# A change to a kernel

A Trainium2 kernel in Tile. Each change is traced through the code before it is run; then its result is given, and at the end why.

## The inputs

From the reference program:

~~~python
D_MODEL = 1024
BATCH = 1
SEQ = 256
DEPTH = 2
CHUNK = 64
N_MIXERS = 2
N_CONV_LAYERS = (DEPTH + 1) // 2
N_MLA_LAYERS = DEPTH // 2
D_FF = 2816
FFN_RES_WEIGHT = 0.5
CONV_WIDTH = 31
N_HEADS = 8
QK_NOPE = 128
QK_ROPE = 64
V_HEAD = 128
Q_LORA = 512
KV_LORA = 256
ROPE_THETA = 10000.0
Q_BLOCK = 128
RMS_EPS = 1e-6
POS_OFFSET_MAX = 65536
kernel_name = "hybrid_conformer_conv_mla_macaron"
_drawn_inputs = setup_inputs
def setup_inputs(seed: int = 0) -> dict:
    key = jax.random.key(seed)
    ks = jax.random.split(key, 24)
    f32 = jnp.float32
    def w(k, shape, fan_in):
        return jax.random.normal(k, shape, f32) * (fan_in ** -0.5)
    def gain(k, shape):
        return 1.0 + 0.02 * jax.random.normal(k, shape, f32)
    x = jax.random.normal(ks[0], (BATCH, SEQ, D_MODEL), f32)
    offset = jax.random.randint(ks[1], (BATCH, 1), 0, POS_OFFSET_MAX, dtype=jnp.int32)
    positions = offset + jnp.arange(SEQ, dtype=jnp.int32)[None, :]
    return {
        "x": x,
        "positions": positions,
        "ffn_norm1": gain(ks[2], (DEPTH, D_MODEL)),
        "ffn1_w1": w(ks[3], (DEPTH, D_MODEL, D_FF), D_MODEL),
        "ffn1_w3": w(ks[4], (DEPTH, D_MODEL, D_FF), D_MODEL),
        "ffn1_w2": w(ks[5], (DEPTH, D_FF, D_MODEL), D_FF),
        "mix_norm": gain(ks[6], (DEPTH, D_MODEL)),
        "ffn_norm2": gain(ks[7], (DEPTH, D_MODEL)),
        "ffn2_w1": w(ks[8], (DEPTH, D_MODEL, D_FF), D_MODEL),
        "ffn2_w3": w(ks[9], (DEPTH, D_MODEL, D_FF), D_MODEL),
        "ffn2_w2": w(ks[10], (DEPTH, D_FF, D_MODEL), D_FF),
        "conv_w_pw1": w(ks[11], (N_CONV_LAYERS, D_MODEL, 2 * D_MODEL), D_MODEL),
        "conv_w_dw": w(ks[12], (N_CONV_LAYERS, CONV_WIDTH, D_MODEL), CONV_WIDTH),
        "conv_norm": gain(ks[13], (N_CONV_LAYERS, D_MODEL)),
        "conv_w_pw2": w(ks[14], (N_CONV_LAYERS, D_MODEL, D_MODEL), D_MODEL),
        "mla_w_a": w(ks[15], (N_MLA_LAYERS, D_MODEL, Q_LORA + KV_LORA + QK_ROPE), D_MODEL),
        "mla_q_norm": gain(ks[16], (N_MLA_LAYERS, Q_LORA)),
        "mla_kv_norm": gain(ks[17], (N_MLA_LAYERS, KV_LORA)),
        "mla_w_uq": w(ks[18], (N_MLA_LAYERS, Q_LORA, N_HEADS, QK_NOPE + QK_ROPE), Q_LORA),
        "mla_w_ukv": w(ks[19], (N_MLA_LAYERS, KV_LORA, N_HEADS, QK_NOPE + V_HEAD), KV_LORA),
        "mla_w_o": w(ks[20], (N_MLA_LAYERS, N_HEADS * V_HEAD, D_MODEL), N_HEADS * V_HEAD),
        "final_norm": gain(ks[21], (D_MODEL,)),
    }
def setup_inputs(seed=0):
    import zlib
    import numpy as np
    out = dict(_drawn_inputs(seed))
    spreads = {}
    factors = {'ffn_norm1': 4.755,
     'mix_norm': 4.206,
     'ffn_norm2': 5.764,
     'conv_norm': 3.963,
     'mla_q_norm': 8.0,
     'mla_kv_norm': 8.0,
     'final_norm': 2.762}
    for name, (base, spread) in spreads.items():
        noise = np.random.default_rng([zlib.crc32(name.encode()), seed]).standard_normal(out[name].shape)
        drawn = base * np.exp(spread * noise) if base else spread * noise
        out[name] = __import__('jax').numpy.asarray(drawn.astype(out[name].dtype))
    for name, factor in factors.items():
        out[name] = (out[name] * factor).astype(out[name].dtype)
    return out
~~~

## The kernel

This version passes the check below. Parts that the changes do not touch are left out, as marked.

~~~python
import math
from contextlib import ExitStack
import numpy as np
import concourse.bass as bass
import concourse.tile as tile
from concourse import mybir
from concourse.masks import make_identity
from concourse._compat import with_exitstack
F32 = mybir.dt.float32
F32R = mybir.dt.float32r
BF16 = mybir.dt.bfloat16
I32 = mybir.dt.int32
AF = mybir.ActivationFunctionType
ALU = mybir.AluOpType
AX = mybir.AxisListType
P = 128
D = 1024
S = 256
NT = S // P
KT = D // P
DFF = 2816
NF = DFF // P
HB = 2048
CHUNK = 64
TAPS = 31
PAD = TAPS - 1
H = 8
NOPE = 128
ROPE = 64
VH = 128
QL = 512
KVL = 256
THETA = 10000.0
EPS = 1e-6
RAW_BUFS = 4
W_BUFS = 4
WARM = 23
PIECES = 2
BEHIND = 6
FAST = (0, 2, 4, 6, 8)
CONV_DVE = ((0, 0, 22, 0), (0, 0, 31, 1), (2, 0, 31, 2), (3, 22, 31, 2), (5, 0, 31, 2), (7, 0, 25, None))
CONV_POOL = ((0, 22, 31, 0), (1, 0, 31, 0), (1, 0, 31, 1), (3, 0, 22, 2), (6, 0, 25, None))
CONV_PE = ((6, 25, 31), (7, 25, 31))
CONV_FIRST = (0, 1)
CONV_LAST = (6, 7)
CONV_QUAD = 4
PH = 4
QO = 9
QT = S // PH
CONV_ORDER = (0, 2, 1, 3, 4, 5, 6, 7)
CONV_PLAIN = 4
SCALE = float((NOPE + ROPE) ** -0.5)
GCOL = {}
# ... lines 54 to 58 left out
NG = _n
def _parts(x, n, bits):
    out = []
    for _ in range(n):
        e = math.frexp(x)[1] - bits
        p = math.floor(x * 2.0 ** -e) * 2.0 ** e
        out.append(p)
        x -= p
    return out + [x]
@with_exitstack
def trunk(ctx: ExitStack, tc: tile.TileContext, x, xt, pos, invf, gains, gfin, wdw, wq,
          f1w13, f1w2, f2w13, f2w2, cw1, cw2, wa, wuq, wukv, wo, out):
    nc = tc.nc
    const = ctx.enter_context(tc.tile_pool(name="const", bufs=1))
    rawp = ctx.enter_context(tc.tile_pool(name="raw", bufs=RAW_BUFS))
    wp = ctx.enter_context(tc.tile_pool(name="w", bufs=W_BUFS))
    xp = ctx.enter_context(tc.tile_pool(name="x", bufs=1))
    tmp = ctx.enter_context(tc.tile_pool(name="tmp", bufs=2))
    small = ctx.enter_context(tc.tile_pool(name="small", bufs=4))
    dram = ctx.enter_context(tc.tile_pool(name="dram", bufs=1, space=bass.MemoryType.DRAM))
    ps = ctx.enter_context(tc.tile_pool(name="ps", bufs=1, space=bass.MemoryType.PSUM))
    n_uid = [0]
    def uid(s):
        n_uid[0] += 1
        return f"{s}_{n_uid[0]}"
    BANKS = {"A": 4, "B": 3, "C": 1}
    def bank(tag, name):
        return ps.tile([P, 512], F32, tag=tag, name=uid(name), bufs=BANKS[tag])
# ... lines 87 to 108 left out
    def order(ins, first):
        tc.add_manual_dep(ins.ins, first.name, mybir.DependencyInfo(
            mybir.DependencyClass.NoSync, mybir.DependencyReason.DATA), reason="order")
    def behind(ins):
        for first in ahead_of.get(ins.ins.engine, [])[-BEHIND:]:
            order(ins, first)
    def load(src, pieces=1):
        if isinstance(src, tuple) and src[0] == "fast":
            return load_fast(src[1])
        if isinstance(src, tuple):
            raw = rawp.tile([P, HB], F32, tag="raw", name=uid("raw"))
# ... lines 120 to 122 left out
        raw = rawp.tile([P, HB], F32, tag="raw", name=uid("raw"))
        hi = wp.tile([P, HB], F32R, tag="hi", name=uid("hi"))
        lo = wp.tile([P, HB], F32R, tag="lo", name=uid("lo"))
# ... lines 126 to 134 left out
    def load_fast(src):
        raw = rawp.tile([P, HB], F32, tag="raw", name=uid("raw"))
        sums = rawp.tile([P, HB], F32, tag="raw", name=uid("sums"))
# ... lines 138 to 144 left out
        for x, cols in ((raw, ((0, 512), (1024, 2048))), (sums, ((0, 1024), (1024, 2048)))):
            hi = wp.tile([P, HB], F32R, tag="hi", name=uid("hi"))
            lo = wp.tile([P, HB], F32R, tag="lo", name=uid("lo"))
# ... lines 148 to 152 left out
    def urgent(f):
        def g(*args, **kw):
            traced = nc.cur_bb.bb.instructions
            n = len(traced)
            with tc.high_priority():
                r = f(*args, **kw)
            last = {ins.engine: ins for ins in traced[n:]}
            for engine, ins in last.items():
                ahead_of.setdefault(engine, []).append(ins)
            return r
        return g
    def slots(b):
        return 2 if isinstance(blocks[b], tuple) and blocks[b][0] == "fast" else 1
    def load_ahead(ahead=W_BUFS - 2):
        b = n_used[0]
        while b < len(blocks) and slots(b) <= ahead:
            ahead -= slots(b)
            b += 1
        load_to(b)
    def load_to(last):
        while len(loaded) < last:
            loaded.append(load(blocks[len(loaded)], PIECES))
    def weights(n=1, more=True, ahead=W_BUFS - 2):
        out = []
        for _ in range(n):
            n_used[0] += 1
            if more:
                load_ahead(ahead)
            else:
                load_ahead(0)
            out.append(loaded[n_used[0] - 1])
        return out
    G = const.tile([P, NG], F32, name="G")
    h = [const.tile([P, D], F32, name=f"h{tb}") for tb in range(NT)]
    nc.scalar.dma_start(G, gains)
    xraw = rawp.tile([P, HB], F32, tag="raw", name="xraw")
    xk = xraw.rearrange("p (k t) -> p k t", t=S)
    nc.scalar.dma_start(xk[:, 1:2], xt[:, 1:2])
    first_raw = [rawp.tile([P, HB], F32, tag="raw", name=uid("raw")) for _ in range(2)]
    first_dma = []
    def fetch(to, src):
        dma = nc.sync.dma_start(to, src)
        if first_dma:
            order(dma, first_dma[-1].ins)
        first_dma.append(dma)
# ... lines 198 to 205 left out
    ident = const.tile([P, P], F32, name="ident")
    make_identity(nc, ident)
    neghalf = const.tile([P, 1], F32, name="neghalf")
    nc.gpsimd.memset(neghalf, -0.5)
    nc.scalar.activation(const.tile([P, 1], F32, name="silu"), neghalf, AF.Silu)
    still = const.tile([P, 256], BF16, name="still")
    nc.vector.memset(still, 0.0)
    def keep_warm(n, tag="C", after=None):
        b = bank(tag, "warm")
        for _ in range(n):
            mm = nc.tensor.matmul(b[:, :256], still[:, :P], still, start=True, stop=True)
            if after is not None:
                order(mm, after.ins)
    keep_warm(WARM)
    def mm3(o, ah, al, bh, bl, start, stop, after=()):
        mm = nc.tensor.matmul(o, ah, bl, start=start, stop=False)
        for a in after:
            order(mm, a.ins)
        nc.tensor.matmul(o, ah, bh, start=False, stop=False)
        return nc.tensor.matmul(o, al, bh, start=False, stop=stop)
    def some(o, kinds, ah, al, bh, bl, start, stop):
        for n, kind in enumerate(kinds):
            mm = nc.tensor.matmul(o, al if kind == "x" else ah, bl if kind == "l" else bh,
                                  start=start and n == 0, stop=stop and n == len(kinds) - 1)
        return mm
    def tbs(tb):
        return slice(tb * P, (tb + 1) * P)
    def rstd(src, n, name, scale_in=1.0):
        ss = small.tile([P, 2], F32, tag="ss", name=uid("ss"))
        for i in range(2):
            squares(ss, src, n, i, scale_in)
        return power(ss, n, name)
    def squares(ss, src, n, i, scale_in=1.0):
        nh = n // 2
        junk = tmp.tile([P, 512], F32, tag="s", name=uid("junk"))
        nc.scalar.activation(junk[:, :nh], src[:, i * nh:(i + 1) * nh], AF.Square, scale=scale_in,
                             accum_out=ss[:, i:i + 1])
    def power(ss, n, name):
        ms = small.tile([P, 2], F32, tag="ms", name=uid("ms"))
        nc.gpsimd.tensor_tensor(ms[:, 0:1], ss[:, 0:1], ss[:, 1:2], op=ALU.add)
        nc.gpsimd.tensor_scalar(ms[:, 1:2], ms[:, 0:1], 1.0 / n, EPS, op0=ALU.mult, op1=ALU.add)
        r = small.tile([P, 1], F32, tag="r", name=uid(name))
        nc.gpsimd.tensor_tensor(r, ms[:, 1:2], neghalf, op=ALU.pow)
        return r
    def transposed(src, q, n, after=(), turned=None):
        b = bank("B", "tp")
        for j in range(n):
            tp = nc.tensor.transpose(b[:, j * P:(j + 1) * P], src[:, (q + j) * P:(q + j + 1) * P], ident)
            if turned is not None:
                turned.append(tp)
            for a in after:
                order(tp, a.ins)
        return b
    @urgent
    def split_rows(src, q, n, gcol, dh, dl, tb, after=(), low_after=(), turned=None):
# ... lines 261 to 272 left out
    class Norm:
        def __init__(self, gname, half=False):
            self.col = GCOL[gname]
            self.half = half
            self.whole = False
            self.xh = xp.tile([P, KT, S], F32R, tag="Xh", name=uid("Xh"))
            self.xl = xp.tile([P, KT, S], F32R, tag="Xl", name=uid("Xl"))
            self.r = [None] * NT
            self.rh = [None] * NT
            self.turned = ()
            self.between = None
        def part(self, tb, q, after=(), low_after=()):
            split_rows(h[tb], 4 * q, 4, self.col, self.xh, self.xl, tb, after, low_after,
                       self.between if tb == 1 else None)
        @urgent
        def rms(self, tb):
            self.r[tb] = rstd(h[tb], D, "R")
            if self.half:
                r = small.tile([P, 1], F32, tag="rh", name=uid("rh"))
                nc.gpsimd.tensor_scalar(r, self.r[tb], 0.5, None, op0=ALU.mult)
                self.rh[tb] = r
        def early(self, i):
            if i == 1:
                self.part(0, 0)
            elif i == 2:
                self.part(0, 1)
                self.rms(0)
            elif i == 3:
                self.part(1, 0)
        def late(self):
            if not self.whole:
                self.part(1, 1)
                self.rms(1)
    @urgent
    def first_rows(X):
        act_last = dve_last = None
        for i in range(2):
            loaded.append((wp.tile([P, HB], F32R, tag="hi", name=uid("hi")),
                           wp.tile([P, HB], F32R, tag="lo", name=uid("lo"))))
# ... lines 312 to 331 left out
    class Plain:
        def __init__(self, gname, act):
            self.col = GCOL[gname]
            self.x = xp.tile([P, KT, S], F32, tag="Xh", name=uid("Xp"))
            self.ss = [small.tile([P, 2], F32, tag="ss", name=uid("ss")) for _ in range(NT)]
            self.turned = []
            self.dg = [xp.tile([P, P], F32, tag=f"dR{tb}", name=uid("dR")) for tb in range(NT)]
        @urgent
        def half(self, tb, i):
            squares(self.ss[tb], h[tb], D, i)
            if tb == 0 and i == 1:
                nc.scalar.activation(small.tile([P, 1], F32, tag="silu", name="sigm"), self.ss[0][:, 1:], AF.Sigmoid)
        @urgent
        def diagonal(self, tb):
            r = power(self.ss[tb], D, "R")
            nc.vector.tensor_scalar(self.dg[tb], ident, r, None, op0=ALU.mult)
        @urgent
        def turn(self, tb, q, after=()):
# ... lines 350 to 363 left out
        def early(self, i):
            self.half(i // 2, i % 2)
            if i % 2 == 1:
                self.diagonal(i // 2)
            if i == 2:
                for q in range(2):
                    self.turn(0, q)
        def late(self, after):
            for q in range(2):
                self.turn(1, q, after)
    class Final:
        def __init__(self, act):
            self.act = act
            self.gf = act.tile([P, D], F32, tag="gf", name="gf")
            nc.sync.dma_start(self.gf, gfin.partition_broadcast(P))
            self.e = [None] * NT
            self.n = [0] * NT
            self.y = {}
        def piece(self, tb, c):
            n = c.stop - c.start
            t = self.act.tile([P, 512], F32, tag="hg", name=uid("hg"), bufs=4)
            q = small.tile([P, 1], F32, tag="fq", name=uid("fq"))
            junk = tmp.tile([P, 512], F32, tag="s", name=uid("junk"))
# ... lines 387 to 390 left out
            if self.n[tb] < D:
                e = small.tile([P, 1], F32, tag="fe", name=uid("fe"))
# ... lines 393 to 395 left out
            r = small.tile([P, 1], F32, tag="r", name=uid("R"))
            m = small.tile([P, 1], F32, tag="ms", name=uid("ms"))
# ... lines 398 to 406 left out
    class Rows:
        def __init__(self, zh, zl, nk, last=False, sh=None, sl=None):
            self.zh, self.zl, self.nk, self.last = zh, zl, nk, last
            self.sh, self.sl = sh, sl
            self.o = {(tb, d): bank("A", "o") for tb in range(NT) for d in range(2)}
            self.begun = set()
            self.early = max(i for i in range(nk // 2 - 2) if sh is None or i not in FAST)
        def begin(self, key):
            first = key not in self.begun
            self.begun.add(key)
            return first
        def mm(self, part, i, tb, d, o, key, f1, o0=0, o1=512, after=()):
            hi, lo = part
            for j in range(2):
                f = 2 * i + j
                c = slice(j * D + d * 512 + o0, j * D + d * 512 + o1)
                mm3(o, self.zh[:, f, tbs(tb)], self.zl[:, f, tbs(tb)], hi[:, c], lo[:, c], self.begin(key),
                    f == f1 - 1, after)
        def block(self, i):
            part, = weights(1, True, W_BUFS - 1)
            for tb in range(NT):
                for d in range(2):
                    apart = self.last and (tb, d) == (1, 1)
                    self.mm(part, i, tb, d, self.o[tb, d], (tb, d), 2 * self.early + 2 if apart else self.nk)
# ... lines 431 to 447 left out
        def fold(self):
            p1, q6, p5, q7 = self.p
            left, right = slice(0, 512), slice(512, D)
            s1, w, z = (tmp.tile([P, 512], F32, tag="s", name=uid("fold")) for _ in range(3))
            v, y = (tmp.tile([P, 512], F32, tag="g", name=uid("fold")) for _ in range(2))
# ... lines 453 to 461 left out
        def finish(self, make_next, act):
            nb = self.nk // 2
            parts = weights(2)
            def add(tb, c, o):
                nc.vector.tensor_add(h[tb][:, c], o, h[tb][:, c])
            if self.last:
# ... lines 468 to 485 left out
    def ffn(X, make_next, beside=lambda: None):
        with tc.tile_pool(name=uid("ffn"), bufs=1) as act:
            return ffn_in(act, X, make_next, beside)
    def ffn_in(act, X, make_next, beside):
        Gh = act.tile([P, NF, S], F32R, tag="Gh", name=uid("Gh"))
        Gl = act.tile([P, NF, S], F32R, tag="Gl", name=uid("Gl"))
        Sh = act.tile([P, 3 * len(FAST), P], F32R, tag="Sh", name=uid("Sh"))
        Sl = act.tile([P, 3 * len(FAST), P], F32R, tag="Sl", name=uid("Sl"))
        first = {}
        def split(dh, dl, x):
            nc.scalar.copy(dh, x)
            nc.vector.tensor_sub(dl, x, dh.bitcast(F32))
        def combine(i, b0, b1):
            n = FAST.index(i)
            sx = act.tile([P, 4, P], F32, tag="sx", name=uid("sx"))
            v = sx.rearrange("p s (i q) -> p s i q", q=32)
            sub = lambda o, a, b: nc.gpsimd.tensor_tensor(o, a, b, op=ALU.subtract)
            sub(v[:, 3], b1[:, 0], b1[:, 1])
            sub(v[:, 0], b0[:, 0], v[:, 3])
            sub(v[:, 1], b1[:, 0], b0[:, 0])
            sub(v[:, 2], b0[:, 1], v[:, 0])
            split(Sh[:, 3 * n:3 * n + 3, :], Sl[:, 3 * n:3 * n + 3, :], sx[:, :3, :])
            split(Gh[:, 2 * i, tbs(1)], Gl[:, 2 * i, tbs(1)], sx[:, 3, :])
        def turn(c, tb, w, g):
            n = w // P
            t = act.tile([P, 512], F32, tag="gt", name=uid("gt"), bufs=2)
            nc.vector.transpose(t[:, :w], g[:, :w].rearrange("p (t j q) -> p j t q", t=n, q=32))
            d = dram.tile([P, w], F32, tag="gd", name=uid("gd"), bufs=4)
# ... lines 514 to 516 left out
            b = act.tile([P, 512], F32, tag="gb", name=uid("gb"), bufs=3)
# ... lines 518 to 528 left out
        for c in range(6):
# ... lines 530 to 567 left out
            for tb in range(NT):
                s = tmp.tile([P, 512], F32, tag="s", name=uid("s"))
                nc.scalar.activation(s[:, :w], u[0, tb][:, :w], AF.Silu, scale=X.r[tb])
                g = tmp.tile([P, 512], F32, tag="g", name=uid("g"))
                nc.vector.scalar_tensor_tensor(g[:, :w], u[0, tb][:, w:] if both else u[1, tb], X.rh[tb], s[:, :w],
                                               op0=ALU.mult, op1=ALU.mult)
                turn(c, tb, w, g)
        o = Rows(Gh, Gl, NF, make_next is Final, Sh, Sl)
        for i in range(NF // 2 - 2):
            (o.fast if i in FAST else o.block)(i)
            beside()
        return o.finish(make_next, act)
    def conv(X, make_next):
        with tc.tile_pool(name="conv", bufs=1) as act:
            return conv_in(act, X, make_next)
    def conv_in(act, X, make_next):
        ones = const.tile([P, P], F32, name="ones")
        nc.gpsimd.memset(ones, 1.0)
        V = act.tile([P, KT, PAD + S], F32, tag="V", name="V")
        nc.gpsimd.memset(V[:, :, :PAD], 0.0)
        Y = act.tile([P, KT, S], F32, tag="Y", name="Y")
        load_to(conv_block[3] + 1)
        WQ = act.tile([P, 4, QO, P], F32, tag="WQ", name="WQ")
        nc.sync.dma_start(WQ, wq)
        VQ = act.tile([P, 4, QO - 1 + QT], F32, tag="VQ", name="VQ")
        nc.gpsimd.memset(VQ[:, :, :QO - 1], 0.0)
        YQ = act.tile([P, PH, QT], F32, tag="YQ", name="YQ")
        acc = [bank(t, "acc") for t in "CB"]
        for a in acc:
            behind(nc.vector.memset(a, 0.0))
        def products(i, part, t, u, after=None):
            w = loaded[conv_block[i]]
            for k in range(KT):
                c = slice(k * 2 * P + part * P, k * 2 * P + (part + 1) * P)
                mm = nc.tensor.matmul(u[:, t], w[:, c], X.x[:, k, t], start=(k == 0), stop=(k == KT - 1))
                if after is not None:
                    order(mm, after.ins)
            return mm
        @urgent
        def glu(i, t, gate, u):
            n = t.stop - t.start
            sg = tmp.tile([P, 512], F32, tag="s", name=uid("sg"))
            nc.scalar.activation(sg[:, :n], gate[:, t], AF.Sigmoid)
            if i == CONV_QUAD:
                v = act.tile([P, PH, QT], F32, tag="vq", name="vq")
                by_phase = lambda a: a.rearrange("p (t f) -> p f t", f=PH)
                nc.vector.tensor_mul(v, by_phase(u[:, t]), by_phase(sg[:, :n]))
                d = dram.tile([P, S], F32, name="vqd")
                nc.sync.dma_start(d, v.rearrange("p f t -> p (f t)"))
                dv = d.rearrange("(g c) (f t) -> f c g t", c=32, t=QT)
                for f in range(PH):
                    nc.sync.dma_start(VQ[32 * f:32 * f + 32, :, QO - 1:], dv[f])
                return
            nc.vector.tensor_mul(V[:, i, PAD + t.start:PAD + t.stop], u[:, t], sg[:, :n])
        def quad(after):
            b = bank("A", "quad")
            for g in range(4):
                for o in range(QO):
                    mm = nc.tensor.matmul(b[:, g * QT:(g + 1) * QT], WQ[:, g, o, :],
                                          VQ[:, g, QO - 1 - o:QO - 1 - o + QT], start=(o == 0), stop=(o == QO - 1))
                    order(mm, after.ins)
            back(b)
            return mm
        @urgent
        def back(b):
            y = act.tile([P, S], F32, tag="vq", name="yq")
            nc.scalar.copy(y, b[:, :S])
            d = dram.tile([P, S], F32, name="yqd")
            nc.sync.dma_start(d, y)
            dv = d.rearrange("(f c) (g t) -> g c f t", c=32, t=QT)
            for g in range(4):
                nc.sync.dma_start(YQ[32 * g:32 * g + 32], dv[g])
        def made(k, t):
            if k != CONV_QUAD:
                return Y[:, k, t], lambda a: a
            return (YQ.rearrange("p f t -> p t f")[:, t.start // PH:t.stop // PH],
                    lambda a: a.rearrange("p (t f) -> p t f", f=PH))
        every = slice(0, S)
        steps = [(i, tbs(tb)) for tb in range(NT) for i in CONV_FIRST]
        steps += [(i, every) for i in range(KT) if i not in CONV_FIRST + CONV_LAST]
        steps += [(i, tbs(tb)) for tb in range(NT) for i in CONV_LAST]
        before = None
        for n, (i, t) in enumerate(steps):
            load_to(conv_block[min(i + 2, KT - 1)] + 1)
            gate, u = bank("A", "gate"), bank("A", "u")
            products(i, 1, t, gate, before)
            mm = products(i, 0, t, u)
            before = mm
            glu(i, t, gate, u)
            if n == 0:
                X.late((mm,))
            if i == CONV_LAST[0] - 1:
                before = quad(mm)
        last_product = before
        behind(nc.scalar.activation(small.tile([P, 1], F32, tag="silu", name="silu2"), neghalf, AF.Silu))
        load_to(conv_block[-4] + 1)
        n_used[0] = max(conv_block.values()) + 1
        part = {}
        odd = {}
        slot = [0]
        def taps_dve(k, j0, j1, t, after={}):
            slot[0] ^= 1
            c = slice(slot[0] * S, slot[0] * S + t.stop - t.start)
            out = Y[:, k, t]
            for j in range(j0, j1):
                v, w = V[:, k, j + t.start:j + t.stop], dw[:, k, j:j + 1]
                y = acc[(j - j0) % 2][:, c]
                if j - j0 < 2:
                    ins = nc.vector.tensor_scalar(y, v, w, None, op0=ALU.mult)
                else:
                    ins = nc.vector.scalar_tensor_tensor(out if j == j1 - 1 else y, v, w, y, op0=ALU.mult, op1=ALU.add)
                if j in after:
                    order(ins, after[j].ins)
                if j > j0:
                    order(ins, before.ins)
                before = ins
            nc.vector.tensor_add(out, acc[(j1 - j0) % 2][:, c], out)
        last_prod = [None]
        def taps_pool(k, j0, j1, t):
            if j1 - j0 < TAPS and k not in part:
                part[k] = act.tile([P, S], F32, name=uid("part"))
            if k not in odd:
                odd[k] = act.tile([P, S], F32, tag="odd", name=uid("odd"))
            y = [(part[k] if k in part else Y[:, k, :])[:, t], odd[k][:, t]]
            for j in range(j0, j1):
                v, w = V[:, k, j + t.start:j + t.stop], dw[:, k, j:j + 1]
                o = y[(j - j0) % 2]
                if j - j0 < 2:
                    nc.scalar.activation(o, v, AF.Copy, scale=w)
                else:
                    p = act.tile([P, S], F32, tag="prod", name=uid("prod"), bufs=6)
                    p = p[:, :t.stop - t.start]
                    last_prod[0] = nc.scalar.activation(p, v, AF.Copy, scale=w)
                    nc.gpsimd.tensor_tensor(o, o, p, op=ALU.add)
            nc.gpsimd.tensor_tensor(y[0], y[0], y[1], op=ALU.add)
        def taps_pe(t, done):
            b = bank("A", "y")
            y = {}
            for i, (k, j0, j1) in enumerate(CONV_PE):
                y[k] = b[:, i * P:(i + 1) * P]
                for j in range(j0, j1):
                    mm = nc.tensor.matmul(y[k], diag[k][:, j - j0, :], V[:, k, j + t.start:j + t.stop],
                                          start=(j == j0), stop=(j == j1 - 1))
                    done.append(mm)
            return y
        msb = {}
        sq = {}
        def square(k, t):
            if k not in sq:
                sq[k] = act.tile([P, S], F32, tag="sq", name=uid("sq"), bufs=4)
            y, view = made(k, t)
            return nc.scalar.activation(view(sq[k][:, t]), y, AF.Square)
        def total(k, tb):
            i = CONV_ORDER.index(k)
            if tb not in msb:
                msb[tb] = bank("B", "ms")
            return nc.tensor.matmul(msb[tb][:, :1], sq[k][:, tbs(tb)], ones[:, :1], start=(i == 0),
                                    stop=(i == KT - 1))
        Z = act.tile([P, KT, S], F32, tag="Z", name="Z")
        Zh = act.tile([P, KT - CONV_PLAIN, S], F32R, tag="Zh", name="Zh")
        Zl = act.tile([P, KT - CONV_PLAIN, S], F32R, tag="Zl", name="Zl")
# ... lines 729 to 732 left out
        def normed(tb, after=()):
            ms = small.tile([P, 1], F32, tag="msc", name=uid("msc"))
            on_dve = [nc.vector.tensor_scalar(ms, msb[tb][:, :1], 1.0 / D, EPS, op0=ALU.mult, op1=ALU.add)]
            rc = small.tile([P, 1], F32, tag="rc", name=uid("rc"))
            nc.gpsimd.tensor_tensor(rc, ms, neghalf, op=ALU.pow)
            dg = act.tile([P, P], F32, tag="dg", name=uid("dg"), bufs=2)
            nc.scalar.activation(dg, ident, AF.Copy, scale=rc)
            rb = bank("AC"[tb], "rb")
            brow[tb] = nc.tensor.matmul(rb[:, :P], ones, dg, start=True, stop=True)
            for a in after:
                order(brow[tb], a.ins)
            for k in rows_order:
                z = act.tile([P, P], F32, tag="z", name=uid("z"), bufs=6)
                y_, view = made(k, tbs(tb))
                zi = nc.vector.tensor_mul(view(z), y_, view(rb[:, :P]))
                g = G[:, g0 + k:g0 + k + 1]
                nc.scalar.activation(Z[:, k, tbs(tb)], z, AF.Silu, scale=g)
                if k < KT - CONV_PLAIN:
                    nc.scalar.activation(Zh[:, k, tbs(tb)], z, AF.Silu, scale=g)
                    nc.vector.tensor_sub(Zl[:, k, tbs(tb)], Z[:, k, tbs(tb)], Zh[:, k, tbs(tb)].bitcast(F32))
            return on_dve[0], zi
        halves = (tbs(0), tbs(1), every)
        for items, taps in ((CONV_DVE, taps_dve), (CONV_POOL, taps_pool)):
            for k, j0, j1, half in items:
                if half is not None:
                    taps(k, j0, j1, halves[half])
        for k, j0, j1, half in CONV_POOL:
            if half is not None and j1 - j0 < TAPS:
                t = halves[half]
                nc.vector.tensor_add(Y[:, k, t], Y[:, k, t], part[k][:, t])
        late = (CONV_QUAD, CONV_LAST[0] - 1)
        for k in CONV_ORDER:
            if k not in CONV_LAST + late:
                square(k, every)
        y, done = {}, {0: [], 1: []}
        sums = {}
        steps_of = {}
        def taps(tb):
            for items, f in ((CONV_DVE, taps_dve), (CONV_POOL, taps_pool)):
                for k, j0, j1, half in items:
                    if half is None:
                        f(k, j0, j1, tbs(tb), *([steps_of] if f is taps_dve else []))
        taps(0)
        for k in late:
            order(square(k, every), last_prod[0].ins)
        for k in CONV_ORDER:
            if k not in CONV_LAST:
                for i in range(NT):
                    order(total(k, i), last_product.ins)
        for tb in range(NT):
            y[tb] = taps_pe(tbs(tb), done[tb])
        def ends(tb, after, after_row):
            t = tbs(tb)
            @urgent
            def add():
                for k in CONV_LAST:
                    a = nc.vector.tensor_add(Y[:, k, t], y[tb][k], part[k][:, t] if k in part else Y[:, k, t])
                    square(k, t)
                for k in CONV_LAST:
                    sums[tb] = total(k, tb)
                    order(sums[tb], after.ins)
                return a
            a = add()
            ms, z = normed(tb, (after_row,))
            steps_of.update({0: a, 4: ms, 9: z})
        n = len(done[1])
        ends(0, done[1][n // 2 + 1], done[1][n * 3 // 4 + 1])
        taps(1)
        o = {}
        def mm(n, tb, d):
            f = rows_order[n]
            after = ()
            if (tb, d) == (0, 0):
                after = {4: [sums[1]], 6: [brow[1]]}[n] if n in (4, 6) else ()
            w = loaded[conv_block[-1 - f // 2]]
            c = slice(f % 2 * D + d * 512, f % 2 * D + d * 512 + 512)
            start, stop = n == 0, n == KT - 1
            if f >= KT - CONV_PLAIN:
                return nc.tensor.matmul(o[tb, d], Z[:, f, tbs(tb)], w[:, c], start=start, stop=stop)
            else:
                hi, lo = w
                return mm3(o[tb, d], Zh[:, f, tbs(tb)], Zl[:, f, tbs(tb)], hi[:, c], lo[:, c], start, stop, after)
        @urgent
        def add(tb, d):
            c = slice(d * 512, d * 512 + 512)
            nc.vector.tensor_add(h[tb][:, c], o[tb, d], h[tb][:, c])
        nxt = None
        for tb in range(NT):
# ... lines 821 to 840 left out
    def rope_tables():
        pi = const.tile([P, NT], I32, name="pi")
        fetch(pi, pos)
        fr = const.tile([P, 32], F32, name="fr")
        fetch(fr, invf)
        pf = const.tile([P, NT], F32, name="pf")
        nc.vector.tensor_copy(pf, pi)
        ang = const.tile([P, NT, 32], F32, name="ang")
        for tb in range(NT):
# ... lines 850 to 853 left out
        k = const.tile(shape, F32, name="turns")
        nc.vector.tensor_scalar(k, a, 1.0 / (2 * math.pi), magic, op0=ALU.mult, op1=ALU.add)
        nc.vector.tensor_scalar(k, k, -magic, None, op0=ALU.add)
        kh = const.tile(shape, F32, name="turns_h")
        nc.vector.tensor_scalar(kh, k, 1.0 / 2048, magic, op0=ALU.mult, op1=ALU.add)
        nc.vector.tensor_scalar(kh, kh, -magic, 2048.0, op0=ALU.add, op1=ALU.mult)
        kl = const.tile(shape, F32, name="turns_l")
        nc.vector.tensor_sub(kl, k, kh)
        r = const.tile(shape, F32, name="red")
# ... lines 863 to 868 left out
        ra = const.tile(shape, F32, name="red_abs")
# ... lines 870 to 872 left out
        cc = const.tile([P, NT, 2, 32], F32, name="cc")
        sn = const.tile([P, NT, 2, 32], F32, name="sn")
# ... lines 875 to 881 left out
    def rope(dst, src, n, cc, sn, tb):
        w = n * 64
        t1 = tmp.tile([P, 512], F32, tag="s", name=uid("rp1"))
        t2 = tmp.tile([P, 512], F32, tag="g", name=uid("rp2"))
        a = t1[:, :w].rearrange("p (n i f) -> p n i f", i=2, f=32)
        b = t2[:, :w].rearrange("p (n i f) -> p n i f", i=2, f=32)
        full = [P, n, 2, 32]
        nc.vector.tensor_tensor(a, src, cc[:, tb, :, :].unsqueeze(1).to_broadcast(full), op=ALU.mult)
        for i in range(2):
            nc.vector.tensor_tensor(b[:, :, i, :], src[:, :, 1 - i, :],
                                    sn[:, tb, i, :].unsqueeze(1).to_broadcast([P, n, 32]), op=ALU.mult)
        nc.vector.tensor_add(dst, t1[:, :w], t2[:, :w])
    def mla(X, make_next, cc, sn):
        with tc.tile_pool(name="mla", bufs=1) as act:
            return mla_in(act, X, make_next, cc, sn)
    def mla_in(act, X, make_next, cc, sn):
        R = X.r
        CQ = act.tile([P, H, S], F32R, tag="CQ", name="CQ")
        CQh, CQl = CQ[:, :4, :], CQ[:, 4:, :]
        CKh = act.tile([P, 2, S], F32R, tag="CKh", name="CKh")
        CKl = act.tile([P, 2, S], F32R, tag="CKl", name="CKl")
        KR = act.tile([P, 2, S], F32, tag="KR", name="KR")
        nc.gpsimd.memset(KR, 0.0)
        mq = const.tile([P, P], BF16, name="mq")
        nc.gpsimd.memset(mq, 0.0)
        nc.gpsimd.memset(mq[0:1, :CHUNK], 1.0)
        mk = const.tile([P, CHUNK], BF16, name="mk")
        nc.gpsimd.memset(mk, 0.0)
        nc.gpsimd.memset(mk[0:1, :], -1e30)
        def low(parts, w, tb):
            u = bank("A", "a")
            for a in range(2):
                hi, lo = parts[a]
                for j in range(4):
                    k = 4 * a + j
                    mm3(u[:, :w], X.xh[:, k, tbs(tb)], X.xl[:, k, tbs(tb)], hi[:, j * w:(j + 1) * w],
                        lo[:, j * w:(j + 1) * w], k == 0, k == KT - 1)
            return u
        @urgent
        def normed(u, n, tb):
            r2 = rstd(u[:, :n], n, "r2", scale_in=R[tb])
            rr = small.tile([P, 1], F32, tag="rr", name=uid("rr"))
            nc.gpsimd.tensor_tensor(rr, r2, R[tb], op=ALU.mult)
            cn = act.tile([P, n], F32, tag=f"cn{n}", name=uid("cn"), bufs=2)
            nc.vector.tensor_scalar(cn, u[:, :n], rr, None, op0=ALU.mult)
            return cn
        def key_rope(u, tb):
            kx = act.tile([P, 64], F32, tag="kx", name=uid("kx"), bufs=2)
            nc.vector.tensor_scalar(kx, u[:, KVL:KVL + ROPE], R[tb], None, op0=ALU.mult)
            kd = act.tile([P, 2, 64], F32, tag="kd", name=uid("kd"), bufs=2)
            for i in range(2):
                rope(kd[:, i, :], kx.rearrange("p (n i f) -> p n i f", n=1, i=2), 1, cc, sn, tb)
            return kd.rearrange("p i f -> p (i f)")
        parts = weights(2, False)
        cq, ck, kd = [], [], []
        for tb in range(NT):
# ... lines 938 to 943 left out
        for tb in range(NT):
# ... lines 945 to 948 left out
        QR = act.tile([P, 4, S], F32, tag="QR", name="QR")
        KN = xp.tile([P, H, S], F32, tag="Xh", name="KN")
        QN = xp.tile([P, H, S], F32, tag="Xl", name="QN")
        VV = act.tile([P, NT, H * VH], F32, tag="VV", name="VV")
        def nope(part, dst, nk, ch, cl, width, h0, heads):
            hi, lo = part
            for i in range(heads[0], heads[1], 2):
                b = bank("A", "nope")
                for e in range(2):
                    for k in range(nk):
                        c = slice(k * width + (i + e) * P, k * width + (i + e + 1) * P)
                        mm3(b[:, e * S:(e + 1) * S], hi[:, c], lo[:, c], ch[:, k, :], cl[:, k, :],
                            k == 0, k == nk - 1)
                nc.scalar.copy(dst[:, h0 + i:h0 + i + 2, :], b.rearrange("p (e t) -> p e t", t=S))
        (hi, lo), = weights()
        qr = []
        for tb in range(NT):
# ... lines 966 to 972 left out
            q = act.tile([P, 512], F32, tag="cn512", name=uid("qrope"), bufs=2)
            rope(q, u.rearrange("p (n i f) -> p n i f", i=2, f=32), H, cc, sn, tb)
            qr.append(q)
        part, = weights()
# ... lines 977 to 982 left out
        for tb in range(NT):
# ... lines 984 to 988 left out
        for tb in range(NT):
# ... lines 990 to 995 left out
        Oh = act.tile([P, H, S], F32R, tag="Oh", name="Oh")
        Ol = act.tile([P, H, S], F32R, tag="CQ", name="Ol")
        def scores(hd):
            b = bank("B", "sc")
            sc = {0: b[:, :P], 1: b[:, P:P + S]}
            for qb in range(NT):
                n = (qb + 1) * P
                nc.tensor.matmul(sc[qb], QN[:, hd, tbs(qb)], KN[:, hd, :n], start=True, stop=False)
                nc.tensor.matmul(sc[qb], QR[:, hd // 2, tbs(qb)], KR[:, hd % 2, :n], start=False, stop=False)
                nc.tensor.matmul(sc[qb][:, n - CHUNK:n], mq, mk, start=False, stop=True)
            return softmax(sc)
        @urgent
        def softmax(sc):
            nm = small.tile([P, NT], F32, tag="nm", name=uid("nm"))
            sm = small.tile([P, NT], F32, tag="sm", name=uid("sm"))
            pr = act.tile([P, 3 * P], F32, tag="pr", name=uid("pr"), bufs=3)
# ... lines 1012 to 1022 left out
        def probs(pr):
            b = transposed(pr, 0, 3)
            pt = act.tile([P, 3 * P], F32, tag="ptT", name=uid("ptT"), bufs=2)
            nc.scalar.copy(pt, b[:, :3 * P])
            return pt
        def values(hd, pt):
            b = bank("C", "pv")
            nc.tensor.matmul(b[:, :S], VV[:, 0, hd * VH:(hd + 1) * VH], pt[:, :S], start=True, stop=False)
            nc.tensor.matmul(b[:, P:S], VV[:, 1, hd * VH:(hd + 1) * VH], pt[:, S:], start=False, stop=True)
            nc.scalar.copy(Oh[:, hd, :], b[:, :S])
            nc.vector.tensor_sub(Ol[:, hd, :], b[:, :S], Oh[:, hd, :].bitcast(F32))
        pr, pt = {}, {}
        pr[0] = scores(0)
        part, = weights()
# ... lines 1037 to 1050 left out
    dw = const.tile([P, KT, TAPS], F32, name="dw")
    diag = {}
    apart = ExitStack()
    dpool = apart.enter_context(tc.tile_pool(name="diag", bufs=1))
    def diagonals():
        fetch(dw, wdw)
        for k, j0, j1 in CONV_PE:
            diag[k] = dpool.tile([P, j1 - j0, P], F32, name=f"diag{k}")
            for j in range(j0, j1):
                behind(nc.scalar.activation(diag[k][:, j - j0, :], ident, AF.Copy, scale=dw[:, k, j:j + 1]))
                yield
    todo = diagonals()
    def beside():
        for _ in range(4):
            next(todo, None)
    X = Norm("ffn1_0", half=True)
    first_rows(X)
    X.whole = True
    X = ffn(X, lambda act: Plain("mix_0", act), beside)
    for _ in todo:
        pass
    X = conv(X, lambda act: Norm("ffn2_0", half=True))
    apart.close()
    X = ffn(X, lambda act: Norm("ffn1_1", half=True))
    X = ffn(X, lambda act: Norm("mix_1"))
    cc, sn = rope_tables()
    X = mla(X, lambda act: Norm("ffn2_1", half=True), cc, sn)
# ... lines 1078 to 1082 left out
    def cols(w, width):
        k, n = w.shape
        return c(w.reshape(k // P, P, n // width, width).transpose(2, 1, 0, 3)).reshape(n // width, P, -1)
    def up(w1, w3):
        a = [cols(w[:, :2560], 512).reshape(5, P, 2, HB).transpose(0, 2, 1, 3).reshape(10, P, HB) for w in (w1, w3)]
        b = cols(np.concatenate([w1[:, 2560:], w3[:, 2560:]], axis=1), 512)
        b = b.reshape(1, P, 2, HB).transpose(2, 0, 1, 3)
        return np.stack([np.concatenate([a[i], b[i]]) for i in range(2)])
    def rows(w):
        k, n = w.shape
        return c(w.reshape(k // (2 * P), 2, P, n).transpose(0, 2, 1, 3)).reshape(k // (2 * P), P, 2 * n)
    def halves(w):
        k, n = w.shape
        return c(w.reshape(2, k // (2 * P), P, n).transpose(0, 2, 1, 3)).reshape(2, P, -1)
# ... lines 1097 to 1143 left out
def build(shapes):
    import concourse.bacc as _bacc
    nc = _bacc.Bacc("TRN2", target_bir_lowering=False, num_devices=1, dynamic_dma_scratch_size=1024)
    args = [nc.dram_tensor(f"in_{n}", s, mybir.dt.from_np(np.dtype(d)), kind="ExternalInput").ap()
            for n, s, d in shapes]
    out = nc.dram_tensor("out", (S, D), F32, kind="ExternalOutput").ap()
    with tile.TileContext(nc, schedule_with_timeline_sim=True) as tc:
        trunk(tc, *args, out)
    return nc
def kernel(**inputs):
    from concourse.bass_utils import run_bass_kernel_spmd as _run
    arrays = _layout(**{k: np.asarray(v) for k, v in inputs.items()})
    nc = build([(n, a.shape, a.dtype) for n, a in arrays.items()])
    r = _run(nc, [{f"in_{n}": a for n, a in arrays.items()}], core_ids=[0])
    return r.results[0]["out"].reshape(1, S, D)
~~~

## The check

Each version is built for the chip and then run in the instruction-level simulator with its race detector on. The run must end, and the outputs must be finite and agree with the reference within bounds. A version can fail by a data race, a semaphore race, a deadlock, NaN or inf, wrong values, a read of memory that it has not written, or a refusal by the build. The simulator fills memory that was never written with NaN and refuses most reads of bytes that still belong to an earlier tile. Tile gives a tile its slot at its first write; tiles of one tag take their slots in the order in which the code first writes them, while other ready work may be reordered; a deadlock over slots is found when the kernel is built. The race detector takes semaphore waits and drains, with what follows from them, as order. Queue order serves between TensorE's matmuls and transposes, except in the row-tile case below; on another engine it does not order a compute instruction's write after an earlier compute instruction's read, whatever the distance. It also counts as data races, when nothing orders them, two engines on one PSUM bank and 32-partition quadrant, reads included; two matmuls from different row tiles of one tiling mode into one bank and quadrant; and two Pool instructions in which different Q7 cores both read or both write the same 16 partitions, the cores being counted from each operand's start partition. A wait on an engine's compute instruction covers its earlier compute instructions. Most reads of SBUF or PSUM bytes last written under another tensor's name are refused, padding included.

## Change 1, to the kernel above

~~~diff
--- before.py
+++ after.py
@@ -38,9 +38,10 @@
 PIECES = 2
 BEHIND = 6
 FAST = (0, 2, 4, 6, 8)
-CONV_DVE = ((0, 0, 22, 0), (0, 0, 31, 1), (2, 0, 31, 2), (3, 22, 31, 2), (5, 0, 31, 2), (7, 0, 25, None))
-CONV_POOL = ((0, 22, 31, 0), (1, 0, 31, 0), (1, 0, 31, 1), (3, 0, 22, 2), (6, 0, 25, None))
-CONV_PE = ((6, 25, 31), (7, 25, 31))
+CONV_DVE = ((0, 0, 31, 0), (0, 0, 31, 1), (2, 0, 31, 2), (3, 22, 31, 2), (5, 0, 31, 2), (7, 0, 23, 0), (7, 0, 31, 1))
+CONV_POOL = ((1, 0, 31, 0), (1, 0, 31, 1), (3, 0, 22, 2), (6, 0, 25, 0), (7, 23, 31, 0), (6, 0, 25, 1))
+CONV_PE = ((6, 25, 31),)
+CONV_GATES = {2: {22: 4}, 5: {10: 6, 18: 7}}
 CONV_FIRST = (0, 1)
 CONV_LAST = (6, 7)
 CONV_QUAD = 4
@@ -603,6 +604,7 @@
                 if after is not None:
                     order(mm, after.ins)
             return mm
+        gated = {}
         @urgent
         def glu(i, t, gate, u):
             n = t.stop - t.start
@@ -611,14 +613,14 @@
             if i == CONV_QUAD:
                 v = act.tile([P, PH, QT], F32, tag="vq", name="vq")
                 by_phase = lambda a: a.rearrange("p (t f) -> p f t", f=PH)
-                nc.vector.tensor_mul(v, by_phase(u[:, t]), by_phase(sg[:, :n]))
+                gated[i, t.start] = nc.vector.tensor_mul(v, by_phase(u[:, t]), by_phase(sg[:, :n]))
                 d = dram.tile([P, S], F32, name="vqd")
                 nc.sync.dma_start(d, v.rearrange("p f t -> p (f t)"))
                 dv = d.rearrange("(g c) (f t) -> f c g t", c=32, t=QT)
                 for f in range(PH):
                     nc.sync.dma_start(VQ[32 * f:32 * f + 32, :, QO - 1:], dv[f])
                 return
-            nc.vector.tensor_mul(V[:, i, PAD + t.start:PAD + t.stop], u[:, t], sg[:, :n])
+            gated[i, t.start] = nc.vector.tensor_mul(V[:, i, PAD + t.start:PAD + t.stop], u[:, t], sg[:, :n])
         def quad(after):
             b = bank("A", "quad")
             for g in range(4):
@@ -637,6 +639,19 @@
             dv = d.rearrange("(f c) (g t) -> g c f t", c=32, t=QT)
             for g in range(4):
                 nc.sync.dma_start(YQ[32 * g:32 * g + 32], dv[g])
+        def taps_pe(t, done, after=None):
+            b = bank("A", "y")
+            y = {}
+            for i, (k, j0, j1) in enumerate(CONV_PE):
+                y[k] = b[:, i * P:(i + 1) * P]
+                for j in range(j0, j1):
+                    mm = nc.tensor.matmul(y[k], diag[k][:, j - j0, :], V[:, k, j + t.start:j + t.stop],
+                                          start=(j == j0), stop=(j == j1 - 1))
+                    if after is not None:
+                        order(mm, after.ins)
+                    done.append(mm)
+            return y
+        y, done = {}, {0: [], 1: []}
         def made(k, t):
             if k != CONV_QUAD:
                 return Y[:, k, t], lambda a: a
@@ -656,8 +671,10 @@
             glu(i, t, gate, u)
             if n == 0:
                 X.late((mm,))
-            if i == CONV_LAST[0] - 1:
+            if (i, t.start) == (CONV_LAST[-1], 0):
                 before = quad(mm)
+                y[0] = taps_pe(tbs(0), done[0], before)
+                before = done[0][-1]
         last_product = before
         behind(nc.scalar.activation(small.tile([P, 1], F32, tag="silu", name="silu2"), neghalf, AF.Silu))
         load_to(conv_block[-4] + 1)
@@ -676,14 +693,16 @@
                     ins = nc.vector.tensor_scalar(y, v, w, None, op0=ALU.mult)
                 else:
                     ins = nc.vector.scalar_tensor_tensor(out if j == j1 - 1 else y, v, w, y, op0=ALU.mult, op1=ALU.add)
-                if j in after:
-                    order(ins, after[j].ins)
+                for a in [after[j]] if j in after else []:
+                    order(ins, a.ins)
+                if j in CONV_GATES.get(k, ()):
+                    order(ins, gated[CONV_GATES[k][j], 0].ins)
                 if j > j0:
                     order(ins, before.ins)
                 before = ins
             nc.vector.tensor_add(out, acc[(j1 - j0) % 2][:, c], out)
         last_prod = [None]
-        def taps_pool(k, j0, j1, t):
+        def taps_pool(k, j0, j1, t, after={}):
             if j1 - j0 < TAPS and k not in part:
                 part[k] = act.tile([P, S], F32, name=uid("part"))
             if k not in odd:
@@ -698,18 +717,10 @@
                     p = act.tile([P, S], F32, tag="prod", name=uid("prod"), bufs=6)
                     p = p[:, :t.stop - t.start]
                     last_prod[0] = nc.scalar.activation(p, v, AF.Copy, scale=w)
-                    nc.gpsimd.tensor_tensor(o, o, p, op=ALU.add)
+                    ins = nc.gpsimd.tensor_tensor(o, o, p, op=ALU.add)
+                    if "power" in after and j >= j0 + 6:
+                        order(ins, after["power"].ins)
             nc.gpsimd.tensor_tensor(y[0], y[0], y[1], op=ALU.add)
-        def taps_pe(t, done):
-            b = bank("A", "y")
-            y = {}
-            for i, (k, j0, j1) in enumerate(CONV_PE):
-                y[k] = b[:, i * P:(i + 1) * P]
-                for j in range(j0, j1):
-                    mm = nc.tensor.matmul(y[k], diag[k][:, j - j0, :], V[:, k, j + t.start:j + t.stop],
-                                          start=(j == j0), stop=(j == j1 - 1))
-                    done.append(mm)
-            return y
         msb = {}
         sq = {}
         def square(k, t):
@@ -734,7 +745,7 @@
             ms = small.tile([P, 1], F32, tag="msc", name=uid("msc"))
             on_dve = [nc.vector.tensor_scalar(ms, msb[tb][:, :1], 1.0 / D, EPS, op0=ALU.mult, op1=ALU.add)]
             rc = small.tile([P, 1], F32, tag="rc", name=uid("rc"))
-            nc.gpsimd.tensor_tensor(rc, ms, neghalf, op=ALU.pow)
+            power_ = nc.gpsimd.tensor_tensor(rc, ms, neghalf, op=ALU.pow)
             dg = act.tile([P, P], F32, tag="dg", name=uid("dg"), bufs=2)
             nc.scalar.activation(dg, ident, AF.Copy, scale=rc)
             rb = bank("AC"[tb], "rb")
@@ -750,28 +761,28 @@
                 if k < KT - CONV_PLAIN:
                     nc.scalar.activation(Zh[:, k, tbs(tb)], z, AF.Silu, scale=g)
                     nc.vector.tensor_sub(Zl[:, k, tbs(tb)], Z[:, k, tbs(tb)], Zh[:, k, tbs(tb)].bitcast(F32))
-            return on_dve[0], zi
+            return on_dve[0], power_, zi
         halves = (tbs(0), tbs(1), every)
         for items, taps in ((CONV_DVE, taps_dve), (CONV_POOL, taps_pool)):
             for k, j0, j1, half in items:
-                if half is not None:
+                if k not in CONV_LAST:
                     taps(k, j0, j1, halves[half])
         for k, j0, j1, half in CONV_POOL:
-            if half is not None and j1 - j0 < TAPS:
+            if k not in CONV_LAST and j1 - j0 < TAPS:
                 t = halves[half]
                 nc.vector.tensor_add(Y[:, k, t], Y[:, k, t], part[k][:, t])
         late = (CONV_QUAD, CONV_LAST[0] - 1)
         for k in CONV_ORDER:
             if k not in CONV_LAST + late:
                 square(k, every)
-        y, done = {}, {0: [], 1: []}
         sums = {}
         steps_of = {}
+        shared = [(k, half) for k, j0, j1, half in CONV_POOL if j1 - j0 < TAPS]
         def taps(tb):
             for items, f in ((CONV_DVE, taps_dve), (CONV_POOL, taps_pool)):
                 for k, j0, j1, half in items:
-                    if half is None:
-                        f(k, j0, j1, tbs(tb), *([steps_of] if f is taps_dve else []))
+                    if k in CONV_LAST and half == tb:
+                        f(k, j0, j1, tbs(tb), steps_of)
         taps(0)
         for k in late:
             order(square(k, every), last_prod[0].ins)
@@ -779,24 +790,27 @@
             if k not in CONV_LAST:
                 for i in range(NT):
                     order(total(k, i), last_product.ins)
-        for tb in range(NT):
-            y[tb] = taps_pe(tbs(tb), done[tb])
+        y[1] = taps_pe(tbs(1), done[1], last_product)
         def ends(tb, after, after_row):
             t = tbs(tb)
             @urgent
             def add():
                 for k in CONV_LAST:
-                    a = nc.vector.tensor_add(Y[:, k, t], y[tb][k], part[k][:, t] if k in part else Y[:, k, t])
+                    x = [y[tb][k]] if k in y[tb] else []
+                    x += [part[k][:, t]] if (k, tb) in shared else []
+                    x += [Y[:, k, t]] if any(i[0] == k for i in CONV_DVE) else []
+                    if len(x) > 1:
+                        a = nc.vector.tensor_add(Y[:, k, t], *x)
                     square(k, t)
                 for k in CONV_LAST:
                     sums[tb] = total(k, tb)
                     order(sums[tb], after.ins)
                 return a
             a = add()
-            ms, z = normed(tb, (after_row,))
-            steps_of.update({0: a, 4: ms, 9: z})
+            ms, pw, z = normed(tb, (after_row,))
+            steps_of.update({0: a, 4: ms, 9: z, "power": pw})
         n = len(done[1])
-        ends(0, done[1][n // 2 + 1], done[1][n * 3 // 4 + 1])
+        ends(0, done[1][1], done[1][n - 1])
         taps(1)
         o = {}
         def mm(n, tb, d):
~~~

### Trace

1. Hunks in order.
   - Constants: channel tile 0 moves wholly to VectorE. Tile 7's first half is split between VectorE (taps 0–22) and Pool (23–30), and its second half is all VectorE. Tile 6's Pool item becomes two items, halves 0 and 1. `CONV_PE` keeps only tile 6, and `CONV_GATES` is new.
   - `glu`: records its multiply in `gated[i, t.start]`.
   - `taps_pe` moves up and gains `after`; its buffer is a tag "A" bank.
   - Step loop: `quad` and the first `taps_pe` move to step (7, half 0).
   - `taps_dve`: gains order edges from `gated`.
   - `taps_pool`: gains `after` and an order edge on "power". Tags "odd" and "prod", and `part`.
   - `normed`: also returns the Pool power instruction.
   - Selection loops: test `CONV_LAST` instead of `half is not None`; `taps` picks `half == tb`.
   - `ends`: builds its operand list, and the indices into `done[1]` change.

2. `CONV_GATES` and `gated`. The steps are (0,t0),(1,t0),(0,t1),(1,t1), tiles 2–5 over `every`, then (6,t0),(7,t0),(6,t1),(7,t1). Is every key present? `gated[4,0]`, `gated[6,0]` and `gated[7,0]` are all set before `taps_dve` is called. Can an edge run backwards? These multiplies read only `u` and `sg`, not the tap results, so nothing returns through `acc`. Tiles 2 and 5 have 31 taps, so j=22, 10 and 18 exist. This closes.

3. PE order and "A" banks. At step (7,t0) the tag order is gate, u, quad, y[0]. `quad` is ordered after the product, `taps_pe` after `quad`, and the next product after `done[0][-1]`, so first writes on PE keep code order. y[0] then holds one of four banks while gate and u of (6,t1) and (7,t1) follow. Even if a later one needs y[0]'s bank, its release is the `ends(0)` add of tile 6. That add needs y[0][6] and `part[6]` of half 0, whose taps read `V[:,6,0:152]`, inside the 158 columns already written. It needs nothing from (7,t1) on that count.

4. `taps_pe` inputs. For tile 6, taps 25..30 at t0 read columns 25..157, which the memset of `PAD` and `glu(6,t0)` write. `diag[6]` has six slices and `diagonals` iterates the same `CONV_PE`. `done[1]` has n=6 entries, so `done[1][1]` and `done[1][5]` are in range.

5. `ends` operands. For tile 6, both halves, the list is `y` and `part[6]`, so two operands. For tile 7 half 0 it is `part[7]` and Y. For tile 7 half 1 it is Y alone, so there is no add, and `a` still comes from tile 6. Tile 6 has no VectorE item, so its unwritten Y is not read before the add. Tile 0 is fully written by two VectorE items, and `shared` excludes it. At most one input of any add is in PSUM, which the Trainium skill's PSUM page requires of a VectorE instruction. No fault.

6. Pool call order. The early loop calls tile 1 (t0, t1) and tile 3 (`every`). `taps(0)` then calls (6,0,25,t0) and (7,23,31,t0). After `ends(0, …)`, `taps(1)` calls (6,0,25,t1). What becomes of the "odd" tile across these?
   `odd[k] = act.tile([P, S], F32, tag="odd", name=uid("odd"))` carries no `bufs`, and the pool is `tc.tile_pool(name="conv", bufs=1)`, so all of them share one slot.
   - Tile 1 takes it, finishes both halves, and releases it.
   - Tile 3 takes it and releases it.
   - `odd[6]` takes it at half 0, j=1.
   - `odd[7]` is first written at j=24 (j−j0=1) by `nc.scalar.activation(o, v, AF.Copy, scale=w)`.
   - Then `taps(1)` finds 6 already in `odd` and reuses the same tile for columns 128..255.

   The release of `odd[6]` depends on all its accessors, so it follows the half-1 taps. `odd[7]` therefore cannot get its slot until tile 6's half 1 has finished. In the version before, Pool handled tile 6 as the last tile for both halves, so no other "odd" tile came between.

7. Does this only delay, or does it close a cycle? In `taps(1)` the argument `steps_of` holds "power", the `pw` of `normed(0)`. The line `if "power" in after and j >= j0 + 6: order(ins, after["power"].ins)` puts the Pool adds at j=6..24 of tile 6 half 1 behind `pw`. Those at j=7, 9, …, 23 read and write `odd[6]`, as does the closing add.
   Backwards from `pw`:
   - it reads `ms`, which reads `msb[0]`;
   - the last writer of `msb[0]` is `total(7, 0)`, which reads `sq[7]`;
   - `square(7, t0)` reads Y of tile 7, half 0;
   - the add that writes it takes `part[7][:, t]`;
   - `part[7]`'s last write is the closing add of `y[0]` and `y[1]`, where `y[1]` is `odd[7]`.

   The chain is: `odd[7]` first write → release of `odd[6]` → half-1 adds of tile 6 → `pw` → `total(7,0)` → `part[7]` complete → `odd[7]`. It is a cycle.

8. Can another schedule break it? Was `steps_of` empty when the half-1 taps were traced? No: `ends(0, …)` runs before `taps(1)` and updates it. Could `odd[7]` be written before `odd[6]` takes the slot? Tiles of one tag are first written in code order, and `odd[6]` comes first. Even without the "power" edge, tile 6 half 1 would have to precede tile 7 half 0; with it the cycle holds on every schedule.

9. Remaining places. "prod" has six buffers, each consumed by the next add. Space: `part[0]` goes and `part[7]` comes, 1 KiB each, while `diag7` (6·128·4 = 3 KiB) goes. "vq" still passes from the gate copy to `yq`. The left-out tail after `mm` does not bear on the cycle, which lies wholly in printed lines.

10. Weighing. Banks, gates, operands and indices close. The one fault is the single "odd" slot: `odd[7]` waits for `odd[6]`, whose later half waits, through the power edge, for a result made from `odd[7]`. It is certain on every schedule and is met when slots are assigned, before anything runs. The forecast is a deadlock found by the build.

Verdict before the run: it deadlocks (chance of passing: 3 in 100).

### Result

The version deadlocked.

~~~text
DeadlockException: Deadlock detected!
Tile odd_419_2488 (needed by I-2490, InstActivation from kernel.py::715) is waiting for a slot of tag 'odd' of pool 'conv' (bufs=1); all of that tag's slots are held by odd_394_2414.
Tile prod_452_2638 (needed by I-2639, InstActivation from kernel.py::719) is waiting for a slot of tag 'prod' of pool 'conv' (bufs=6); all of that tag's slots are held by prod_421_2494, prod_423_2500, prod_425_2506, prod_449_2629, prod_450_2632, prod_451_2635.
Tile raw_515_2915 (needed by I-2918, InstDMACopy from kernel.py::130) is waiting for a slot of tag 'raw' of pool 'raw' (bufs=4); all of that tag's slots are held by raw_306_1989, raw_307_1991, raw_482_2740, raw_485_2748.
If the tiles on a line above must be live at the same time, raise bufs= for their tag or give some of them another tag.
  line 1170, in kernel: nc = build([(n, a.shape, a.dtype) for n, a in arrays.items()])
  line 1164, in build: with tile.TileContext(nc, schedule_with_timeline_sim=True) as tc:
~~~

## Trying a fix

Steps 6 and 7 found this fault: `odd_419` is `odd[7]`, waiting at line 715 for the one slot that `odd_394`, `odd[6]`, holds. The `prod` and `raw` lines likely follow from the stall. This repair supplies a second live slot; `bufs=2` keeps every edge.

~~~diff
--- before.py
+++ after.py
@@ -707,5 +707,5 @@
                 part[k] = act.tile([P, S], F32, name=uid("part"))
             if k not in odd:
-                odd[k] = act.tile([P, S], F32, tag="odd", name=uid("odd"))
+                odd[k] = act.tile([P, S], F32, tag="odd", name=uid("odd"), bufs=2)
             y = [(part[k] if k in part else Y[:, k, :])[:, t], odd[k][:, t]]
             for j in range(j0, j1):
~~~

Tiles 1 and 3 release both slots, so `odd[6]` and `odd[7]` can live together and `part[7]` completes without the half-1 taps. Tile 7's six products come before tile 6's half-1 products, so the adds behind the power cannot starve it. The second slot costs 1 KiB per partition, against 3 KiB freed by `diag7`. What remains is a hidden second fault, in the left-out tail or in the moved order edges. Chance of passing: 86 in 100.

The patched version passed the check.

The run confirms the cause and shows that the extra slot fits: with `bufs=2` the build completes and the outputs agree. The patch cures the fault; it adds no order edge and takes back no line of the change, giving up only that space. The run does not prove that the `prod` and `raw` waits came from the stall, though both went with it. The patched version was not run on a chip.

## Why change 1 failed

The rule is that a tile keeps its slot until its last use. A tile cached per item in `odd` and used again in a later call must therefore not share a lone slot with a tile first written between its two uses, if that later use is ordered behind a result of the tile between. The power edge supplies that order here.

Before the change, tile 6 was the only Pool item left for `taps`, in both halves, and there was no power edge.

On a chip. The build stops while the instructions are being ordered, so no program exists and nothing reaches a chip.

The trace in hindsight. Steps 6 and 7 decided it: the single slot in step 6, then the way back through `pw` in step 7. The message bears out the slot order that step 8 uses. One clause of step 7 is false: the closing add reads `odd[6]` but does not write it, since its output is `y[0]`, here `part[6]`; as a reader it still holds back the release, so the cycle stands. Step 9 passes over "prod" with "each consumed by the next add"; the message lists that tag as full, which fits adds blocked by the cycle. The bank reasoning of step 3 met no objection in the run of the patched version, and no second fault showed.

To carry over. When a change interleaves halves of several items through tiles cached per item under one tag, find each tile's last use and follow its order edges and data dependencies backwards. If that path needs a later tile of the same tag that can get no slot before that last use, the build deadlocks.
